# A change to a kernel

A Trainium2 kernel in Tile. Each change is traced through the code before it is run; then its result is given, and at the end why.

## The inputs

From the reference program:

~~~python
D_MODEL = 1024
BATCH = 1
SEQ = 1024
DEPTH = 2
N_A = DEPTH // 2
N_B = DEPTH - N_A
MEM_LEN = 256
MEM_HEADS = 4
MEM_DH = D_MODEL // (2 * MEM_HEADS)
MEM_WIDTH = MEM_HEADS * MEM_DH
GLA_HEADS = 4
GLA_DV = D_MODEL // (2 * GLA_HEADS)
GLA_DK = GLA_DV // 2
GLA_QK = GLA_HEADS * GLA_DK
GLA_V = GLA_HEADS * GLA_DV
GLA_RANK = 16
GLA_TAU = 16.0
GLA_CHUNK = 64
NSA_HEADS = 8
NSA_GROUPS = 2
NSA_HPG = NSA_HEADS // NSA_GROUPS
NSA_DH = D_MODEL // (2 * NSA_HEADS)
NSA_WIDTH = NSA_HEADS * NSA_DH
KV_WIDTH = NSA_GROUPS * NSA_DH
CMP_BLOCK = 32
CMP_STRIDE = 16
CMP_HIDDEN = 256
SEL_BLOCK = 64
SEL_TOPN = 16
WINDOW = 512
Q_BLOCK = 128
FFN_DIM = ((8 * D_MODEL // 3 + 127) // 128) * 128
CONV_WIDTH = 3
EPS = 1e-6
A_PROJ = 2 * GLA_QK + 2 * GLA_V + GLA_RANK + MEM_WIDTH
B_PROJ = NSA_WIDTH + 3 * NSA_HEADS + MEM_WIDTH
SHARED_KV_PROJ = 6 * KV_WIDTH
kernel_name = 'yoco_gla_nsa_hybrid'
F32 = jnp.float32
~~~

The reference program's inputs, by name, type and shape:

~~~text
x: float32 [1, 1024, 1024]
mem: float32 [1, 256, 1024]
g_mix: float32 [2, 1024]
g_ffn: float32 [2, 1024]
g_mem: float32 [2, 1024]
w_mem_kv: float32 [2, 1024, 1024]
w_up: float32 [2, 1024, 5632]
conv_w: float32 [2, 3, 2816]
conv_b: float32 [2, 2816]
w_down: float32 [2, 2816, 1024]
a_w_in: float32 [1, 1024, 2064]
a_w_alpha: float32 [1, 16, 256]
a_b_alpha: float32 [1, 256]
a_g_head: float32 [1, 128]
a_w_out: float32 [1, 1024, 1024]
g_kv: float32 [1024]
w_kv: float32 [1024, 768]
pe_k: float32 [32, 64]
pe_v: float32 [32, 64]
w_ck1: float32 [2048, 256]
w_ck2: float32 [256, 64]
w_cv1: float32 [2048, 256]
w_cv2: float32 [256, 64]
b_w_in: float32 [1, 1024, 1048]
b_w_out: float32 [1, 1024, 1024]
g_final: float32 [1024]
~~~

## The kernel

This version passes the check below. Parts that the changes do not touch are left out, as marked.

~~~python
from contextlib import ExitStack
import concourse.bass as bass
import concourse.tile as tile
from concourse import mybir
from concourse._compat import with_exitstack
F32 = mybir.dt.float32
F32R = mybir.dt.float32r
U8 = mybir.dt.uint8
AF = mybir.ActivationFunctionType
ALU = mybir.AluOpType
AX = mybir.AxisListType
P = 128
# ... lines 13 to 19 left out
LEVELS = (64, 32, 16, 8, 4, 2, 1)
# ... lines 21 to 27 left out
def kernel_body(
# ... lines 29 to 39 left out
    a_w: bass.AP,
    a_wv: bass.AP,
    a_walr: bass.AP,
    w_alpha: bass.AP,
    a_wo: bass.AP,
    kv_w: bass.AP,
    kv_v: bass.AP,
    pe: bass.AP,
    w_c1: bass.AP,
    w_c2: bass.AP,
    b_w: bass.AP,
    b_wo: bass.AP,
    out: bass.AP,
):
    nc = tc.nc
    cp = ctx.enter_context(tc.tile_pool(name="cp", bufs=1))
    wp = ctx.enter_context(tc.tile_pool(name="wp", bufs=1))
    sp = ctx.enter_context(tc.tile_pool(name="sp", bufs=4))
    pp = ctx.enter_context(tc.tile_pool(name="pp", bufs=8, space=bass.MemoryType.PSUM))
    dp = ctx.enter_context(tc.tile_pool(name="dp", bufs=1, space=bass.MemoryType.DRAM))
    count = [0]
    def nm(s):
        count[0] += 1
        return f"{s}_{count[0]}"
    def U(dt=F32, s="u"):
        return wp.tile([P, HT], dt, tag="u", name=nm(s), bufs=14)
    def V(dt=F32, s="v"):
        return wp.tile([P, 2 * HT], dt, tag="v", name=nm(s), bufs=32)
    def PS(s="ps"):
        return pp.tile([P, HT], F32, tag="ps", name=nm(s))
    def S(shape, dt=F32, s="s", bufs=4):
        return sp.tile(list(shape), dt, tag=s, name=nm(s), bufs=bufs)
    def f(t):
        return t.bitcast(F32)
    def hs(half):
        return slice(half * HT, (half + 1) * HT)
    def blend(*gens):
        live = [[0.0, total, g] for g, total in gens]
        while live:
            it = min(live, key=lambda e: e[0] / e[1])
            try:
                y = next(it[2])
            except StopIteration:
                live.remove(it)
                continue
            it[0] += y
            yield y
    def weave(*gens):
        drain(blend(*gens))
    def later(t, g):
        yield t
        yield from g
    def drain(g):
        for _ in g:
            pass
    def take(g, n):
        for _, y in zip(range(n), g):
            yield y
    mm = nc.tensor.matmul
    cs = cp.tile([P, C_ALL], F32, name="cs")
    idu = cp.tile([P, 2 * P], F32, name="idu")
    ident = idu[:, K_ID : K_ID + P]
    umat = idu[:, K_U : K_U + P]
    ones = U(s="ones")
    nc.vector.memset(ones[:, :P], 1.0 / D)
    nc.vector.memset(ones[:, P : 2 * P], 1.0 / P)
    on_dr, on_hr = (cp.tile([P, P], F32R, name=s) for s in ("on_dr", "on_hr"))
    for t, c in ((on_dr, 0), (on_hr, P)):
        nc.gpsimd.tensor_copy(t, ones[:, c : c + P])
    on_d = f(on_dr)
    epsc = cp.tile([P, 1], F32, name="epsc")
    nc.vector.memset(epsc, EPS)
    onec = cp.tile([P, 1], F32, name="onec")
    nc.vector.memset(onec, 1.0)
    LN_EXP = "natural_log_exp_and_others"
    nc.scalar.preload_act_table_set(LN_EXP)
    def follow(n, after, reason):
        tc.add_manual_dep(
            n.ins,
            after.ins.name,
            mybir.DependencyInfo(mybir.DependencyClass.NoSync, mybir.DependencyReason.DATA),
# ... lines 121 to 127 stand in the diff
    def col(c):
        return cs[:, c : c + 1]
    def wrl(s, n=1024):
        return wp.tile([P, n], F32R, tag="wrl", name=nm(s), bufs=6)
    def wraw(src, n=1024, s="w", gain=None):
        raw = wp.tile([P, n], F32, tag="raw", name=nm(s), bufs=4)
        nc.sync.dma_start(raw, src)
        if gain is not None:
            scaled(raw, *gain)
        return raw
    def scaled(raw, c, k, eng=None):
        rv = raw.rearrange("p (k c) -> p k c", k=k)
        g = cs[:, c : c + k].unsqueeze(2).broadcast_to(list(rv.shape))
        (eng or nc.vector).tensor_tensor(rv, rv, g, ALU.mult)
    def wload(src, n=1024, s="w", gain=None):
        return wsplit(wraw(src, n, s, gain), n, s)
    def wsplit(raw, n=1024, s="w"):
        wr, wl = wrl(s + "r", n), wrl(s + "l", n)
        split_act[0] = nc.scalar.activation(wr, raw, AF.Copy)
        split_low[0] = nc.vector.tensor_tensor(wl, raw, f(wr), ALU.subtract)
        return wr, wl
    split_act = [None]
    split_low = [None]
    down_act = [None]
    def kc(t):
        return t.rearrange("p (k c) -> p k c", k=KT)
    def wtile(src, s="w", gain=None, eng=None):
        wr, wl = wload(src, n=src.shape[-1], s=s, gain=None if gain is None else (gain, KT, eng))
        return tuple(t.rearrange("p (k c) -> p k c", c=P) for t in (wr, wl))
    def projg(ps, w, h):
        wr, wl = w
        n = len(h)
        for k in range(n):
            hr, hl = h[k]
            mm(ps, wr[:, k, :], hr, start=(k == 0), stop=False)
            mm(ps, wr[:, k, :], hl, start=False, stop=False)
            mm(ps, wl[:, k, :], hr, start=False, stop=(k == n - 1))
            if k % 2 == 1:
                yield 1.3
    def proj(ps, w, h):
        drain(projg(ps, w, h))
    def ahead_of(makers):
        nxt = makers[0]()
        for make in makers[1:] + [lambda: None]:
            now, nxt = nxt, make()
            yield now
    def packed(src, n, s, gain=None, eng=None):
        raw = S([P, 256], s="praw", bufs=1)[:, : KT * n]
        (eng or nc.gpsimd).dma_start(raw, src)
        if gain is not None:
            scaled(raw, gain, KT)
        w = wrl(s)
        nc.gpsimd.memset(f(w), 0.0)
        rv = raw.rearrange("p (k c) -> p k c", k=KT)
        wv = kc(w)
        nc.scalar.activation(wv[:, :, 0:n], rv, AF.Copy)
        nc.vector.tensor_tensor(wv[:, :, 32 : 32 + n], rv, f(w).rearrange("p (k c) -> p k c", k=KT)[:, :, 0:n], ALU.subtract)
        return wv
    def packed_proj(ps, w, h):
        for k in range(KT):
            hr, hl = h[k]
            mm(ps, w[:, k, :], hr, start=(k == 0), stop=False)
            mm(ps, w[:, k, :], hl, start=False, stop=(k == KT - 1))
    def rl_into(r, l, src, scale=None, chain=None):
        if scale is None:
            a = nc.scalar.activation(r, src, AF.Copy)
            b = nc.vector.tensor_tensor(l, src, f(r), ALU.subtract)
        else:
            a = nc.scalar.activation(r, src, AF.Copy, scale=scale)
            b = nc.vector.scalar_tensor_tensor(l, src, scale, f(r), ALU.mult, ALU.subtract)
        if chain is not None:
            for n, op in enumerate((a, b)):
                if chain[n] is not None:
                    follow(op, chain[n], "order")
                chain[n] = op
        return a
    def rl(src, scale=None, s="rl"):
        t = V(F32R, s)
        r, l = t[:, :HT], t[:, HT:]
        rl_into(r, l, src, scale)
        return r, l
    root = [None]
    def inv_rms(ms, n, y=None, a=None):
        y = U(s="rs") if y is None else y
        a = U(s="rt") if a is None else a
# ... lines 213 to 215 left out
        nc.vector.scalar_tensor_tensor(a[:, :n], ms, EPS, a[:, :n], ALU.add, ALU.mult)
        nc.vector.tensor_scalar(a[:, :n], a[:, :n], -0.5, 1.5, ALU.mult, ALU.add)
        nc.vector.tensor_tensor(y[:, :n], y[:, :n], a[:, :n], ALU.mult)
        return y
    class Norm:
# ... lines 221 to 225 left out
        def square(self, xt, s):
            t = U(s=s)[:, : self.w]
            a = nc.scalar.activation(t, xt, AF.Square)
            if self.past is not None:
                follow(a, self.past, "order")
            return t
        def add(self, xt):
            j = self.n % 2
            self.n += 1
            if self.acc[j] is None:
# ... lines 236 to 267 left out
    def gained(get, rs, gc, h, odd=(1, 3, 5, 7)):
        for k in range(KT):
            hf = U(s="hf")
            eng = nc.gpsimd if k in odd else nc.vector
            eng.tensor_tensor(hf, get(k), rs, ALU.mult)
            h.append(rl(hf, None if gc is None else col(gc + k), s="h"))
            yield 1.0
    def normed(norm, get, gc, h):
        yield from gained(get, norm.done(), gc, h)
    def reload(src, half, eng=None):
        def get(k):
            t = U(s="xre")
            (eng or nc.sync).dma_start(t, src[k, :, hs(half)])
            return t
        return get
    class MemKV:
        def __init__(self, l):
            self.l = l
        def load(self, eng):
            self.w0 = wraw(w_mk[self.l, 0], s="wmk")
            if self.l == 0:
                self.xm = [U(s="mem") for _ in range(4)]
            else:
                two = [V(s="mem") for _ in range(2)]
# ... lines 292 to 297 left out
        def prepare(self):
            M = 256
            for j in range(4):
                t = V(F32R, "mh")
                for i in range(2):
                    c = col(C_MEM + 8 * self.l + 2 * j + i)
                    r, lo = t[:, i * M : (i + 1) * M], t[:, HT + i * M : HT + (i + 1) * M]
                    rl_into(r, lo, self.xm[j][:, i * M : (i + 1) * M], c)
# ... lines 306 to 326 left out
        def project(self):
# ... lines 328 to 331 left out
            for j in range(2):
                ps = PS("mk")
                pk.append(ps)
                for i in range(2):
                    w = tuple(kc(t) for t in wsplit(self.w0, s="wmk")) if i + j == 0 else wtile(w_mk[l, 2 * j + i], "wmk")
# ... lines 337 to 343 left out
            for j in range(2):
                t = U(s="mkf")
                nc.vector.tensor_tensor(
                    t.rearrange("p (i m) -> p i m", i=2), pk[j].rearrange("p (i m) -> p i m", i=2), rsb, ALU.mult
                )
                self.K.append(rl(t, s="mK"))
            pv = [PS("mv") for _ in range(2)]
            for k2 in range(4):
                wr, wl = wload(w_mv[l, k2], s="wmv")
                for i in range(2):
                    k = 2 * k2 + i
# ... lines 355 to 373 left out
    class MemHead:
        def __init__(self, mkv, hd, half):
            self.mkv, self.hd, self.half = mkv, hd, half
        def query(self, w, h, rs):
# ... lines 378 to 380 left out
            nc.vector.scalar_tensor_tensor(t, pq, -(P**-0.5), rs, ALU.mult, ALU.mult)
# ... lines 382 to 384 left out
            rl_into(*self.q, t, None, ends)
            query_low.append(ends[1])
        def scores(self):
# ... lines 388 to 418 left out
            for t in range(4):
                sl = slice(t * M, (t + 1) * M)
                nc.vector.tensor_scalar(pt[:, sl], pt[:, sl], rc[:, t : t + 1], None, ALU.mult)
# ... lines 422 to 444 left out
    class Attend:
        def __init__(self, n):
            self.heads = []
            order = [("scores", 0), ("scores", 1)]
            for i in range(n):
                order.append(("turn", i))
                if i + 2 < n:
                    order += [("scores", i + 2), ("value", i)]
            self.order = order + [("value", i) for i in range(n - 2, n)]
        def step(self):
            if self.order and self.order[0][1] < len(self.heads):
                what, i = self.order.pop(0)
                getattr(self.heads[i], what)()
        def rest(self):
            while self.order:
                self.step()
                yield 1.2
    def mem_query(mkv, jobs, att, rs, gain=None):
        tiles = ahead_of([lambda wsrc=wsrc: wtile(wsrc, "wmq", gain) for _, wsrc, _ in jobs])
        for (hd, _, hh), w in zip(jobs, tiles):
# ... lines 465 to 468 left out
    def beside(dense, att, first, every):
        for n, y in enumerate(dense):
            yield y
            if n >= first and (n - first) % every == 0 and att.order:
# ... lines 473 to 475 left out
    def om_prep(half, om, have=()):
        get = reload(om_d, half)
        for k in range(KT):
            om.append(rl(have[k] if k < len(have) else get(k), s="om"))
            yield 1.0
    def out_proj(wsrc, half, xsrc, norm, om):
        def weight(m):
            w = wtile(wsrc[m], "wo")
            if wsrc is a_wo and half == 0 and m == 1:
                follow(split_low[0], query_low[6], "order")
            return w
        for m, w in enumerate(ahead_of([lambda m=m: weight(m) for m in range(KT)])):
            if xs[m] is None:
# ... lines 489 to 491 left out
            ps = PS("op")
            yield from projg(ps, w, om)
            nc.vector.tensor_tensor(xv, ps, xv, ALU.add)
            norm.add(xv)
            nc.scalar.dma_start(x_r[m, :, hs(half)], xv)
    def second_half(op, wsrc, xsrc, nn, gc):
        om = []
        def prep():
            yield 6.0
            yield from om_prep(1, om)
        weave((op, 5.2 * KT), (prep(), 10.0 + 6.0))
        B = {}
        weave(
            (out_proj(wsrc, 1, xsrc, nn[1], om), 41.0),
            (blocks0(nn[0], gc, B), 20.0),
        )
        return B, blocks1(nn[1], gc, B)
    def scaled_x(half, rs, gc, ks_):
        for k in ks_:
            xv = xs[k][:, hs(half)]
            nc.vector.scalar_tensor_tensor(xv, xv, col(gc + k), rs, ALU.mult, ALU.mult)
    def blocks0(norm, gc, B):
        yield 4.0
        rs = norm.done(True)
        yield 1.0
        for r, ks_ in ((1, (0, 1, 2, 3)), (2, (4, 5, 6, 7))):
            B[r] = []
            for k in ks_:
                scaled_x(0, rs, gc, (k,))
                B[r].append(rl(xs[k][:, hs(0)], s="B"))
                yield 2.0
    def blocks1(norm, gc, B):
        rs = norm.done()
        yield "norm"
        lo, hi = xs[:4], xs[4:]
        a, b = hs(0), hs(1)
        tt = nc.vector.tensor_tensor
        for r in (7, 6, 5, 4, 3):
            B[r] = []
        for j in range(4):
            scaled_x(1, rs, gc, (j, 4 + j))
            nc.sync.dma_start(h_d[j], hi[j][:, b])
            tt(lo[j][:, b], hi[j][:, b], lo[j][:, b], ALU.subtract)
            tt(lo[j][:, a], lo[j][:, b], lo[j][:, a], ALU.add)
            B[6].append(rl(lo[j][:, a], s="B"))
        for j in range(4):
            B[7].append(rl(lo[j][:, b], s="B"))
        past = yield "67"
        for j in range(4):
            for op in (
                tt(lo[j][:, b], hi[j][:, b], lo[j][:, a], ALU.subtract),
                tt(hi[j][:, a], hi[j][:, a], lo[j][:, a], ALU.subtract),
            ):
                follow(op, past, "order")
            B[5].append(rl(lo[j][:, b], s="B"))
        yield "5"
        for j in range(4):
            B[4].append(rl(hi[j][:, a], s="B"))
        yield "4"
        for j in range(4):
            t = U(s="hre")
            nc.sync.dma_start(t, h_d[j])
            B[3].append(rl(t, s="B"))
        yield "3"
    wal = cp.tile([65, 256], F32, name="wal")
    umask = cp.tile([P, len(LEVELS), 64], U8, name="umask")
    ind = cp.tile([P, 2], F32, name="ind")
    nc.vector.memset(ind, 0.0)
    for p in range(2):
        nc.vector.memset(ind[p * 64 : p * 64 + 64, p : p + 1], 1.0)
    head_gain = cp.tile([P, 1], F32, name="head_gain")
    def mix_a():
        mkv = MemKV(0)
        state = [None]
        def stats(half, h=None):
            n = Norm()
            chain = [None, None]
            tvs = []
            if half == 0:
                cg = S([P, KT], s="cg", bufs=1)
# ... lines 572 to 586 stand in the diff
            for k2, tv in enumerate(tvs):
                for i in range(2):
                    if h is not None:
                        k = 2 * k2 + i
# ... lines 591 to 598 stand in the diff
                    n.past = split_act[0]
                for i in range(2):
                    n.add(tv[:, i, :])
                    yield 0.5
            yield 2.0
            rs[half] = n.done(half == 1)
            rst[half] = n.by_token()
            yield 1.0
        def second_x(h):
            get = reload(x, 1, nc.gpsimd)
            for k in range(KT):
                h.append(rl(get(k), col(C_MIX + k), s="h"))
                yield 1.0
        def qkv_a(half, h, eng=None):
            kt, qt = V(s="gk"), V(s="gq")
            def evac(ps, q, hp):
                t = (kt, qt)[q]
                src, sc = (a.rearrange("p (c t) -> p c t", c=4) for a in (ps, rs[half]))
                dst = t.rearrange("p (c h t) -> p c h t", c=4, h=2)[:, :, hp, :]
                nc.vector.scalar_tensor_tensor(dst, src, (1.0, 0.125)[q], sc, ALU.mult, ALU.mult)
            late = []
            if w0:
                ws = [tuple(kc(t) for t in w) for w in w0]
                pair = [PS("qk") for _ in range(2)]
                for steps in (((0, 0), (1, 0)), ((0, 1), (1, 1))) + tuple(((k, 0), (k, 1)) for k in range(2, KT)):
                    for k, m in steps:
                        hr, hl = h[k]
                        wr, wl = ws[m]
                        mm(pair[m], wr[:, k, :], hr, start=(k == 0), stop=False)
                        mm(pair[m], wr[:, k, :], hl, start=False, stop=False)
                        mm(pair[m], wl[:, k, :], hr, start=False, stop=(k == KT - 1))
                    yield 1.3
                late += [(pair[m], 0, m) for m in range(2)]
            for q in range(1 if w0 else 0, 2):
                for hp in range(2):
                    w = wtile(a_w[2 * (1 - q) + hp], "wqk")
                    ps = PS("qk")
                    yield from projg(ps, w, h)
                    late.append((ps, q, hp))
                    if len(late) > 1 and rs[half] is not None:
                        evac(*late.pop(0))
            while late:
                evac(*late.pop(0))
            wq = packed(a_walr, 16, "walr", eng=eng)
            pa = PS("alr")
            packed_proj(pa, wq, h)
            aT = U(s="aT")
            nc.vector.tensor_tensor(aT[0:64, :], pa[0:64, :], rs[half][0:64, :], ALU.mult)
            nc.gpsimd.memset(aT[64:65, :], 1.0)
            yield 3.5
            g = gla(half, kt, qt, vts[half], aT, srs[half])
            self_out.append(g)
            yield from blend((values(half, h), 21.0), (take(g, (0, 9)[half]), 6.0))
        def values(half, h):
            pv = [PS("gv") for _ in range(4)]
            for k2 in range(4):
                wr, wl = wload(a_wv[k2], s="wv")
                for i in range(2):
                    k = 2 * k2 + i
                    r = wr[:, hs(i)]
                    lo = wl[:, hs(i)]
                    for c in range(4):
                        hr, hl = h[k][0][:, c * P : (c + 1) * P], h[k][1][:, c * P : (c + 1) * P]
                        mm(pv[c], hr, r, start=(k == 0), stop=False)
                        mm(pv[c], hr, lo, start=False, stop=False)
                        mm(pv[c], hl, r, start=False, stop=(k == KT - 1))
                        for _ in range(2):
                            if between:
                                between.pop(0)()
                    if half == 1:
                        yield 2.6
                if half == 0:
                    yield 5.2
            for c2 in range(2):
                v = V(s="vt")
                for i in range(2):
                    c = 2 * c2 + i
                    nc.scalar.activation(v[:, hs(i)], pv[c], AF.Copy, scale=rst[half][:, c : c + 1])
                    vts[half].append(v[:, hs(i)])
        def gate_weight(half, r):
            w = wtile(a_w[4 + r], "wr")
            if half == 0 and r == 0:
                gate_low[0] = split_low[0]
                for op in third_level:
                    follow(op, gate_low[0], "order")
            return w
        def gate_gen(half, h, sr, w0=None):
            srv = [V(s="sr") for _ in range(2)]
            def weight(r):
                return w0 if r == 0 and w0 is not None else gate_weight(half, r)
            for r, w in enumerate(ahead_of([lambda r=r: weight(r) for r in range(4)])):
# ... lines 690 to 692 left out
                nc.vector.tensor_tensor(s, ps, rs[half], ALU.mult)
# ... lines 694 to 697 left out
        gate_low, third_level = [None], []
        between = []
        def blocks(t, n):
            return t.rearrange("p (k n) -> p k n", n=n)
        def gla(half, kt, qt, vt, aT, sr):
            if half == 0:
                nc.vector.tensor_scalar(head_gain, col(C_HEAD), -0.5, None, ALU.mult)
            A = [V(s="A") for _ in range(2)]
            qk = V(s="gqk")
            nc.vector.tensor_tensor(qk, kt, qt, ALU.mult)
            la = V(s="la")
            e = V(s="ge")
            pd = None
            def sums(o):
                mm(pd[:, 2 * o : 2 * o + 2], qk[:, o * P : (o + 1) * P], ind, start=True, stop=True)
            def diagonal():
                dd = S([P, 16], s="dd", bufs=2)
                nc.scalar.activation(dd, pd[:, 0:16], AF.Copy)
                for j in range(2):
                    nc.vector.tensor_tensor(
                        blocks(A[j], P),
                        ident.unsqueeze(1).broadcast_to([P, 8, P]),
                        dd[:, 8 * j : 8 * j + 8].unsqueeze(2).broadcast_to([P, 8, P]),
                        ALU.mult,
                    )
            for j in range(2):
                pz = PS("z")
                for c in range(2):
                    o = (2 * j + c) * P
                    mm(pz[:, c * 256 : (c + 1) * 256], aT[0:65, o : o + P], wal, start=True, stop=True)
                ej = e[:, hs(j)]
                nc.scalar.activation(ej, pz, AF.Abs)
                nc.scalar.activation(ej, ej, AF.Exp, scale=-1.0)
                nc.scalar.activation(ej, ej, AF.Ln, bias=onec)
                nc.vector.scalar_tensor_tensor(la[:, hs(j)], pz, 0.0, ej, ALU.min, ALU.subtract)
                if half == 1 and j == 1:
                    pd = PS("diag")
                    between.extend([lambda o=o: sums(o) for o in range(8)])
                yield (0.9, (0.05, 0.75)[j])[half]
            if half == 0:
                pd = PS("diag")
                for o in range(8):
                    sums(o)
                diagonal()
                yield 0.9
            else:
                while between:
                    yield 0.1
            b = V(s="b")
            for j in range(2):
                pb = PS("b")
                for i in range(4):
                    o = j * HT + i * P
                    mm(pb[:, i * P : (i + 1) * P], la[:, o : o + P], umat, start=True, stop=True)
                nc.scalar.activation(b[:, hs(j)], pb, AF.Copy)
                if half == 1 and j == 1:
                    diagonal()
                yield (0.9, (0.05, 0.75)[j])[half]
            def lev(L):
                d = V(s="dec")
                bv = b.rearrange("p (k u l) -> p k u l", u=2, l=L)
                dv = d.rearrange("p (k u l) -> p k u l", u=2, l=L)
                n = 2 * HT // (2 * L)
                end = bv[:, :, 0, L - 1 : L].broadcast_to([P, n, L])
                two = [
                    nc.vector.tensor_tensor(dv[:, :, 0, :], end, bv[:, :, 0, :], ALU.subtract),
                    nc.vector.tensor_tensor(dv[:, :, 1, :], bv[:, :, 1, :], end, ALU.subtract),
                ]
                if half == 0 and L == LEVELS[2]:
                    third_level.extend(two)
                    if gate_low[0] is not None:
                        for op in two:
                            follow(op, gate_low[0], "order")
                nc.scalar.activation(d, d, AF.Exp)
                z = V(s="z")
                nc.gpsimd.memset(z, 0.0)
                tv = kt.rearrange("p (k u l) -> p k u l", u=2, l=L)
                nc.vector.tensor_tensor(dv[:, :, 0, :], dv[:, :, 0, :], tv[:, :, 0, :], ALU.mult)
                for p in range(2):
                    pr = slice(p * 64, p * 64 + 64)
# ... lines 778 to 784 stand in the diff
            for n, L in enumerate(LEVELS):
                if n + 2 < len(LEVELS):
                    ready.append(lev(LEVELS[n + 2]))
                d, z = ready[n]
                pl = [PS("lev") for _ in range(2)]
                for j in range(2):
                    for i in range(4):
                        o = 4 * j + i
                        mm(
                            pl[j][:, i * P : (i + 1) * P],
                            d[:, o * P : (o + 1) * P],
                            z[:, o, :],
                            start=True,
                            stop=True,
                        )
                    late = A[j].rearrange("p (h k u l) -> p h k u l", h=8, u=2, l=L)[:, :, :, 1, :]
                    got = pl[j].rearrange("p (h k l) -> p h k l", h=8, l=L)
                    if L >= 32:
                        for k in range(64 // L):
                            rows = slice(2 * L * k, 2 * L * k + L)
                            nc.scalar.activation(late[rows, :, k, :], got[rows, :, k, :], AF.Copy)
                    else:
                        mask = umask[:, n].rearrange("p (k l) -> p k l", l=L)
                        nc.vector.copy_predicated(late, mask.unsqueeze(1).broadcast_to([P, 8, 64 // L, L]), got)
                    yield 0.9
            qe = V(s="qe")
            nc.scalar.activation(qe, b, AF.Exp)
            dl = S([P, 8], s="dl", bufs=2)
            nc.vector.tensor_copy(dl, blocks(qe, P)[:, :, P - 1])
            nc.vector.tensor_tensor(qe, qe, qt, ALU.mult)
            kd = V(s="kd")
            end = blocks(b, P)[:, :, P - 1 : P].broadcast_to([P, 8, P])
            nc.vector.tensor_tensor(blocks(kd, P), end, blocks(b, P), ALU.subtract)
            nc.scalar.activation(kd, kd, AF.Exp)
            nc.vector.tensor_tensor(kd, kd, kt, ALU.mult)
            kT = V(s="kT")
            for j in range(2):
                pk = PS("kdT")
                for i in range(4):
                    o = j * HT + i * P
                    nc.tensor.transpose(pk[:, i * P : (i + 1) * P], kd[:, o : o + P], ident)
                nc.scalar.activation(kT[:, hs(j)], pk, AF.Copy)
                yield 0.5
            for j in range(2):
                po = [PS("go") for _ in range(2)]
                for c2 in range(2):
                    c = 2 * j + c2
                    last = half == 1 and c == 3
                    first = state[0] is None
                    v = vt[c]
                    if not last:
                        pst = PS("st")
                        for hp in range(2):
                            o = c * 256 + hp * P
                            mm(
                                pst[:, hp * 256 : (hp + 1) * 256],
                                kT[:, o : o + P],
                                v[:, hp * 256 : (hp + 1) * 256],
                                start=True,
                                stop=True,
                            )
                        new = S([P, 3 * P], s="state", bufs=2)[:, : 2 * P].rearrange("p (a b) -> p a b", a=2)
                        for hp in range(2):
                            for p in range(2):
                                pr = slice(p * 64, p * 64 + 64)
                                add = pst[pr, hp * 256 + p * P : hp * 256 + (p + 1) * P]
                                if first:
                                    nc.vector.tensor_copy(new[pr, hp, :], add)
                                else:
                                    nc.vector.scalar_tensor_tensor(
                                        new[pr, hp, :],
                                        state[0][pr, hp, :],
                                        dl[pr, 2 * c + hp : 2 * c + hp + 1],
                                        add,
                                        ALU.mult,
                                        ALU.add,
                                    )
                    def decayed(hp, begin):
                        for p in range(2):
                            o = c * 256 + hp * P
# ... lines 865 to 890 left out
                ob = [U(s="gob") for _ in range(2)]
                for p in range(2):
                    nc.scalar.activation(ob[p], po[p], AF.Copy)
                sqs = [U(s="gsq") for _ in range(2)]
                parts = []
                for p in range(2):
                    nc.scalar.activation(sqs[p], ob[p], AF.Square)
                    parts.append(rl(sqs[p], s="gsp"))
                yield 0.9
                for p in range(2):
                    sq = sqs[p]
                    ms = PS("gms")
                    for k, part in enumerate(parts[p]):
# ... lines 904 to 909 left out
                    nc.vector.scalar_tensor_tensor(sq, ms, EPS, sq, ALU.add, ALU.mult)
                    nc.vector.scalar_tensor_tensor(a, sq, 3.0, a, ALU.subtract, ALU.mult)
                    nc.vector.scalar_tensor_tensor(a, ob[p], head_gain, a, ALU.mult, ALU.mult)
                    for hp in range(2):
# ... lines 914 to 916 left out
                        nc.vector.tensor_tensor(av, av, sv, ALU.mult)
# ... lines 918 to 926 left out
        w0 = []
# ... lines 928 to 932 left out
        for to, src in ((cs, cst), (idu, kst[:, : 2 * P]), (wal, w_alpha), (mf[:, :448], msk)):
            nc.sync.dma_start(to, src)
        nc.gpsimd.tensor_copy(umask, mf[:, :448].rearrange("p (l u) -> p l u", u=64))
        w0.clear()
# ... lines 937 to 941 left out
        for half in range(2):
            def fill():
                jobs = [(hd, a_w[8 + hd], [(half, h[half])]) for hd in range(4)]
# ... lines 945 to 970 left out
    def ffn(l, blocks_, after):
# ... lines 972 to 974 left out
        nn = [Norm(w) for _, w in ends]
        silu = [None]
        ring = {}
        def slot(what, n, make):
            if what not in ring:
                ring[what] = [make() for _ in range(n)]
# ... lines 981 to 984 left out
        def either(n):
            if "A" not in ring:
                ring["A"] = [(V(F32R, "Ah"), V(F32R, "Al")) for _ in range(2)]
            return ring["A"][n]
        def raws():
            return [wp.tile([P, 1024], F32, tag="raw", name=nm("wu"), bufs=4) for _ in range(2)]
        class Up:
# ... lines 992 to 995 left out
            def load(self, k=None):
                if k is None:
                    self.load(0)
                    k = 1
                if k == 0:
                    self.raw = slot("raw", 2, raws)
# ... lines 1002 to 1004 left out
            def split(self, keys, src, hi, lo, past=None):
                a = nc.scalar.activation(hi, src, AF.Copy)
                b = nc.vector.tensor_tensor(lo, src, f(hi), ALU.subtract)
                if past is not None:
                    follow(a, past[0], "order")
                    follow(b, past[1], "order")
# ... lines 1011 to 1034 left out
            def product(self, ps, r, first, stop, behind=None):
                hi, lo = self.A[r]
                for j in range(4):
# ... lines 1038 to 1040 left out
                    if j == 0 and behind is not None:
                        follow(m, behind, "order")
# ... lines 1043 to 1093 left out
            def p4(self):
# ... lines 1095 to 1101 left out
                self.ended = nc.vector.tensor_tensor(self.c[0], self.c[0], self.t, ALU.mult)
                self.stored = self.store("B11" if self.mate is None else "B21", self.c[0])
# ... lines 1104 to 1106 left out
            def taps(self, src, edge, past=None):
# ... lines 1108 to 1110 left out
                for tap, sh in ((1, 1), (0, 2)):
                    op = nc.vector.scalar_tensor_tensor(
                        c[:, sh:], src[:, : HT - sh], col(cw + tap), c[:, sh:], ALU.mult, ALU.add
                    )
                    if past is not None:
                        follow(op, past, "order")
                    if edge is not None:
                        nc.vector.scalar_tensor_tensor(
                            c[:, :sh], edge[:, 2 - sh :], col(cw + tap), c[:, :sh], ALU.mult, ALU.add
# ... lines 1120 to 1125 left out
            def act0(self):
                self.act(0)
                self.acted = silu[0]
                follow(self.acted, root[0], "table")
            def act(self, half):
                silu[0] = nc.scalar.activation(self.c[half], self.c[half], AF.Silu)
            def end(self):
                self.c.append(self.taps(self.q, self.edge))
                self.act(1)
                nc.vector.tensor_tensor(self.c[1], self.c[1], self.up, ALU.mult)
            def mixed(self):
                def tt(past, *a):
                    op = nc.vector.tensor_tensor(*a)
                    if past is not None:
                        follow(op, past, "order")
                if self.mate is None:
# ... lines 1142 to 1172 left out
        def ahead(then, after):
            if after is not None:
                after.load(1)
            if then is not None and then.early:
                then.again()
        def run(u, last, then, after):
            nxt = [then] if then is not None else []
            u.p6()
            if after is not None:
# ... lines 1182 to 1212 left out
            if then is not None and then.s1 is None and not then.early:
# ... lines 1214 to 1217 left out
        order = []
        for i in range(2, PRE):
            order += [us[PRE + i - 2], us[i]]
        order += us[2 * PRE - 2 :] + [None]
        pair = us[:2]
        seq = pair + order[:-1]
# ... lines 1224 to 1246 left out
        then = order[0]
        each(order[:2], "load")
# ... lines 1249 to 1256 left out
        for u, then, after_ in zip(order, order[1:], order[2:] + [None]):
# ... lines 1258 to 1270 left out
        def fetch(i, to, src):
            d = nc.sync.dma_start(to, src)
            follow(d, prior[0] if i != 2 else us[-1].stored, "order")
# ... lines 1274 to 1288 left out
        def operand(i):
# ... lines 1290 to 1294 left out
            made = None
# ... lines 1296 to 1306 left out
            if r == 6:
                made = s2_()
            elif r == 7 and not soon:
                made = s3_()
            elif r == 5 and not soon:
                made = s1_again()
# ... lines 1313 to 1320 left out
            src = {4: a22, 6: a22, 2: a12, 3: a12}.get(r)
            if src is None:
                src = a21 if r == 7 else a11
            for t, ring_, k in ((src, a_ring, na), (raw_ring[i % AHEAD], b_ring, nb)):
# ... lines 1325 to 1327 left out
                made = made or b
                out_.append(w)
            if prior[1] is not None:
                follow(made, prior[1], "order")
# ... lines 1332 to 1341 left out
        def fetch_x(half, ks_):
            for k in ks_:
                if xs[k] is None:
# ... lines 1345 to 1381 left out
        def product(i, ps, ms, c=slice(0, HT), stop=False):
# ... lines 1383 to 1394 left out
        def down():
# ... lines 1396 to 1409 left out
            for i, (p, n) in enumerate(steps):
# ... lines 1411 to 1418 left out
                if n == 0 and r not in (2, 3):
                    ps[which] = [PS("dn") for _ in range(4)]
# ... lines 1421 to 1440 left out
            for t0, w in segs_:
                c = slice(t0, t0 + w)
# ... lines 1443 to 1481 left out
    def mix_b(second, h, rs, rst):
# ... lines 1483 to 1490 left out
        ckt = [[V(s="ck") for _ in range(2)] for _ in range(2)]
# ... lines 1492 to 1494 left out
        def comp_in(kind, half, ps):
            t = U(s="kcs")
            nc.vector.tensor_tensor(t, ps, rs[half], ALU.mult)
            pv = t.rearrange("p (m j) -> p j m", j=16)
            for jh in range(2):
                ck = ckt[kind][jh].rearrange("p (j g n) -> p j g n", j=8, g=2)
                js = slice(8 * jh, 8 * jh + 8)
                m0 = 1 - half
                for g in range(2):
                    gr = slice(g * 64, g * 64 + 64)
# ... lines 1505 to 1511 left out
        for kind in range(2):
            wkc.append(wtile(kv_w[kind], "wkc", G_KV, nc.gpsimd))
            follow(split_act[0], down_act[0], "order")
# ... lines 1515 to 1527 left out
        hid = [S([P, 3 * P], s="state", bufs=2)[:, : 2 * P].rearrange("p (a b) -> p a b", a=2) for _ in range(2)]
        rows = [slice(0, 64), slice(64, 128)]
        kr = [[V(F32R, "kr") for _ in range(2)] for _ in range(2)]
        kl = [[V(F32R, "kl") for _ in range(2)] for _ in range(2)]
        def keys(kind):
            def evac(half, pk):
                ps = U(s="ksf")
                nc.vector.tensor_tensor(ps, pk, rs[half], ALU.mult)
# ... lines 1536 to 1546 left out
        def compress():
            for kind in range(2):
                ph = [PS("hid") for _ in range(2)]
# ... lines 1550 to 1564 left out
        def mem_all():
# ... lines 1566 to 1568 left out
            while len(att.order) > 3:
# ... lines 1570 to 1573 left out
        cw = [S([P, 2 * W], F32R, s="state", bufs=2).rearrange("p (j w) -> p j w", j=2) for _ in range(2)]
# ... lines 1575 to 1600 left out
        q2 = [[None, None] for _ in range(4)]
        late_split = []
        def queries(m):
            def evac(half, pq):
                ps = U(s="qf")
                nc.vector.tensor_tensor(ps, pq, rs[half], ALU.mult)
                t = q2[m][half] = V(F32R, "q2")
                def split(g):
# ... lines 1609 to 1611 left out
                    nc.vector.scalar_tensor_tensor(t[b, hs(g)], ps[a, :], sc, f(t)[a, hs(g)], ALU.mult, ALU.subtract)
# ... lines 1613 to 1623 left out
        def values(half, cs_):
            pv = [PS("nv") for _ in cs_]
            NG = 256 + 24
            for k2 in range(4):
                raw = wraw(kv_v[k2], 2 * NG, "wnv")
                eng = nc.gpsimd if half else nc.vector
                rv = raw[:, : 2 * NG].rearrange("p (i c) -> p i c", i=2)
                for c0, c1, gain in ((0, 256, G_KV), (256, NG, G_B)):
                    part = rv[:, :, c0:c1]
                    g = cs[:, gain + 2 * k2 : gain + 2 * k2 + 2].unsqueeze(2).broadcast_to([P, 2, c1 - c0])
                    eng.tensor_tensor(part, part, g, ALU.mult)
                wr, wl = wsplit(raw[:, : 2 * NG], 2 * NG, "wnv")
                for i in range(2):
                    k = 2 * k2 + i
# ... lines 1638 to 1646 left out
            for ps, c in zip(pv, cs_):
                if val[half] is None:
# ... lines 1649 to 1651 left out
                nc.vector.tensor_scalar(ope[:, 4 * half + c, :], ps[:, 256:NG], tok, -87.0, ALU.mult, ALU.max)
# ... lines 1653 to 1668 left out
        class Unit:
# ... lines 1670 to 1678 left out
            def first(self, before=None):
# ... lines 1680 to 1689 left out
                for i in range(2):
# ... lines 1691 to 1703 left out
                    for br, (t, n, banks) in enumerate(((ss, qt + 1, [[w * P] for w in split_keys(qt + 1)]), (sw, nw, near))):
# ... lines 1705 to 1711 left out
                        for pi, bank in enumerate(banks):
# ... lines 1713 to 1732 left out
                            if nbank >= 2:
                                step = next(owed, None)
                                if nbank == 2 and step is not None:
                                    follow(step, met, "order")
# ... lines 1737 to 1744 left out
            def factors(self):
# ... lines 1746 to 1750 left out
                met = nc.vector.scalar_tensor_tensor(rcf, smf, 1e-30, ope[:, qt, 6 * u : 6 * u + 6], ALU.max, ALU.mult)
                nc.vector.reciprocal(rcf, rcf)
                yield met
                for i in range(2):
                    ss, sw = self.sc[i]
                    comp = self.sc[0][1][:, self.oc + 64 * i : self.oc + 64 * i + ncmp]
                    for br, src in ((1, ss[:, : (qt + 1) * P]), (2, sw[:, : nw * P]), (0, comp)):
                        if br == 0 or (br == 2 and i == 1 and qt >= 4):
                            nc.gpsimd.tensor_scalar(src, src, rc[:, i, br : br + 1], None, ALU.mult)
                        elif br == 2 and i == 0:
                            nc.scalar.activation(src, src, AF.Copy, scale=rc[:, i, br : br + 1])
                        else:
                            nc.vector.tensor_scalar(src, src, rc[:, i, br : br + 1], None, ALU.mult)
# ... lines 1764 to 1785 left out
            def third(self):
# ... lines 1787 to 1790 left out
                for n, (pf, c, br, k) in enumerate(items):
                    for i in range(2):
# ... lines 1793 to 1805 left out
                        if n < 2:
                            follow(m, self.turned, "order")
# ... lines 1808 to 1821 left out
        for i in range(n + 2):
# ... lines 1823 to 1844 left out
            if i == n - 1:
                get = reload(om_d, 0)
                ready = [get(k) for k in range(4)]
# ... lines 1848 to 1853 left out
    def finish(seg, rs):
        t0, w = seg
        for k in range(KT):
# ... lines 1857 to 1859 left out
            nc.vector.scalar_tensor_tensor(o[:, k % 2], xv, col(C_FIN + k), rs, ALU.mult, ALU.mult)
# ... lines 1861 to 1869 left out
    def closed(o, k0, seg, rs, parts=(0, 2), past=None):
        for k in parts:
            part = o[:, k : k + 2]
            m = nc.vector.tensor_tensor(part, part, rs.unsqueeze(1).broadcast_to(list(part.shape)), ALU.mult)
            if past is not None:
                follow(m, past, "order")
# ... lines 1876 to 1898 left out
def _layout(a):
# ... lines 1900 to 1906 left out
    def cols(v):
# ... lines 1908 to 1913 left out
    cst[:, C_MIX : C_MIX + 16] = cols(a["g_mix"])
    cst[:, C_FFN : C_FFN + 16] = cols(a["g_ffn"])
    cst[:, C_MEM : C_MEM + 16] = cols(a["g_mem"])
    cst[:, C_KV : C_KV + 8] = cols(a["g_kv"])
    cst[:, C_FIN : C_FIN + 8] = cols(a["g_final"])
    cst[:, C_HEAD] = a["a_g_head"][0]
    cst[:, C_CW:C_CB] = a["conv_w"].reshape(2, 3, NF, P).transpose(3, 0, 2, 1).reshape(P, -1)
    cst[:, C_CB:C_ALL] = cols(a["conv_b"])
# ... lines 1922 to 1933 left out
    msk = np.zeros((P, len(LEVELS), 64), f32)
    u = np.arange(64)[None, :]
    for n, L in enumerate(LEVELS):
        msk[:, n] = (q // (2 * L) == u // L) & (q % (2 * L) < L)
# ... lines 1938 to 1943 left out
    i["a_w"] = mt(np.concatenate([w[:, 0:512], w[:, 1024:1536], w[:, 1552:2064]], axis=1))
# ... lines 1945 to 1989 left out
~~~

## The check

Each version is built for the chip and then run in the instruction-level simulator with its race detector on. The run must end, and the outputs must be finite and agree with the reference within bounds. A version can fail by a data race, a semaphore race, a deadlock, NaN or inf, wrong values, a read of memory that it has not written, or a refusal by the build. The simulator fills memory that was never written with NaN and refuses most reads of bytes that still belong to an earlier tile. Tile gives a tile its slot at its first write; tiles of one tag take their slots in the order in which the code first writes them, while other ready work may be reordered; a deadlock over slots is found when the kernel is built.

## Change 1, to the kernel above

~~~diff
--- before.py
+++ after.py
@@ -121,7 +121,7 @@
             reason=reason,
         )
     warm = PS("warm")
-    for _ in range(13):
+    for _ in range(11):
         mm(warm[:, :P], ones[:, :P], ones[:, :P], start=True, stop=True)
     def back_to_exp(after):
         follow(nc.scalar.preload_act_table_set(LN_EXP), after, "table")
@@ -572,15 +572,16 @@
                 nc.scalar.dma_start(cg, cst[:, C_MIX : C_MIX + KT])
                 raws = [wp.tile([P, 1024], F32, tag="raw", name=nm("wqk"), bufs=4) for _ in range(2)]
                 w0.extend((wrl("wqkr"), wrl("wqkl")) for _ in range(2))
-                parts = {0: [(0, 0)], 1: [(1, 0)], 3: [(0, 1)], 4: [(1, 1)]}
+                parts = {0: [(0, 0, 2)], 1: [(1, 0, 2)], 2: [(0, 2, 4)], 3: [(1, 2, 4), (0, 4, 8)], 4: [(1, 4, 8)]}
             for k2 in range(4):
                 t = V(s="x0")
                 tv = t.rearrange("p (k t) -> p k t", k=2)
                 if half == 0:
                     for i in range(2):
                         nc.sync.dma_start(tv[:, i, :], x[2 * k2 + i, :, hs(half)])
-                        for m, j in parts.get(2 * k2 + i, []):
-                            nc.sync.dma_start(raws[m][:, hs(j)], a_w[2 + m, :, hs(j)])
+                        for m, c0, c1 in parts.get(2 * k2 + i, []):
+                            cols = slice(c0 * P, c1 * P)
+                            nc.sync.dma_start(raws[m][:, cols], a_w[2 + m, :, cols])
                 else:
                     nc.gpsimd.dma_start(tv, x[2 * k2 : 2 * k2 + 2, :, hs(half)].rearrange("k p t -> p k t"))
                 tvs.append(tv)
@@ -591,8 +592,9 @@
                         t = V(F32R, "h")
                         h.append((t[:, :HT], t[:, HT:]))
                         n.past = rl_into(*h[-1], tv[:, i, :], cg[:, k : k + 1], chain)
-                        for m, j in parts.get(k, []):
-                            rl_into(w0[m][0][:, hs(j)], w0[m][1][:, hs(j)], raws[m][:, hs(j)], None, chain)
+                        for m, c0, c1 in parts.get(k, []):
+                            cols = slice(c0 * P, c1 * P)
+                            rl_into(w0[m][0][:, cols], w0[m][1][:, cols], raws[m][:, cols], None, chain)
                         yield 1.0
             for k2, tv in enumerate(tvs):
                 if half == 0:
@@ -778,7 +780,11 @@
                     zv = z[pr].rearrange("p (o q k l) -> p o q k l", q=2, k=64 // L, l=L)[:, :, p]
                     d5 = d[pr].rearrange("p (o k u l) -> p o k u l", o=8, u=2, l=L)[:, :, :, 1, :]
                     q5 = qt[pr].rearrange("p (o k u l) -> p o k u l", o=8, u=2, l=L)[:, :, :, 1, :]
-                    (nc.gpsimd if p > half else nc.vector).tensor_tensor(zv, d5, q5, ALU.mult)
+                    made = (nc.gpsimd if p > half else nc.vector).tensor_tensor(zv, d5, q5, ALU.mult)
+                    if half == 0 and p == 0 and L == LEVELS[1]:
+                        third_level.append(made)
+                        if gate_low[0] is not None:
+                            follow(made, gate_low[0], "order")
                 return d, z.rearrange("p (o q) -> p o q", o=8)
             ready = [lev(LEVELS[0]), lev(LEVELS[1])]
             yield (0.9, 0.3)[half]
~~~

### Trace

**Step 1. Hunks in order.**
- Warm-up loop: `range(13)` becomes `range(11)`. It touches the PSUM tile `warm` (tag "ps") and reads `ones[:, :P]`.
- `parts`: two 512-column pieces per weight become three pieces, given as (m, c0, c1) in blocks of 128 columns.
- Loads: `raws[m][:, cols]` (tag "raw") is read from `a_w[2 + m, :, cols]` on the sync queue.
- Splits: `rl_into` on the same `cols` of `w0[m][0]`, `w0[m][1]` (tag "wrl") and `raws[m]`, in `chain`.
- `lev`: the `z` product is now named `made`. For half 0, p 0, L 32 it joins `third_level` and may receive a NoSync edge to `gate_low[0]`.

**Step 2. Warm-up.** Each trip is `mm(warm[:, :P], ones[:, :P], ones[:, :P], start=True, stop=True)`, so each overwrites the same 128 columns. Eleven writes leave what thirteen leave. The region and the first write of the tile stay the same. Only the time for which the array is kept busy changes.

**Step 3. Do the pieces cover the weights?** For m = 0 they are blocks 0-2 at k=0, 2-4 at k=2 and 4-8 at k=3. For m = 1 they are 0-2 at k=1, 2-4 at k=3 and 4-8 at k=4. In columns each weight gets 0:256, 256:512 and 512:1024, which is 1024 with no gap or overlap. The load and split loops read the same dictionary through `.get(2 * k2 + i, [])` and `.get(k, [])`, with k = 2*k2 + i. At k=3 the list holds two tuples, and both loops unpack three names. `cols` is a local slice here; the function of that name lives in `_layout`, a different scope.

**Step 4. Is every split fed by its own load?** First trip: x block 0 goes to `tv[:, 0, :]`, then `raws[0][:, 0:256]` is loaded; the split reads exactly `raws[0][:, 0:256]`. At k=3, `raws[1][:, 256:512]` and `raws[0][:, 512:1024]` are loaded, then split. Last trip with a piece: k=4, `raws[1][:, 512:1024]`. Loads are traced before their splits, so a read after write is tracked on each. The Trainium skill's DMA page says that DMAs on one queue may complete out of order and that only the full semaphore shows landed data; nothing here leans on queue order, because each split waits on the DMA whose bytes it reads.

**Step 5. Slots and chain.** The first write of `raws[0]` is still at k=0 and that of `raws[1]` at k=1. The "wrl" order is w0[0] high and low, then w0[1] high and low, as at first touch. No tile is added. The chain on ScalarE runs h0, w0a, h1, w1a, h2, w0b, h3, w1b, w0c, h4, w1c, h5 to h7; VectorE has the same order of lows. Each entry needs an earlier or own load, so no entry waits on a later one. `n.past` still takes the return for h, not for a weight. Operands are fp32 in SBUF with an F32R output for the high part and the same engines, at starts that are multiples of 1024 bytes.

**Step 6. Does a projection read a block before its split is traced?** `qkv_a` reads `wr[:, k, :]` for m = 0 at k 0 and 1, then m = 1 at k 0 and 1: both are in the first pieces, 0:256. At the step for k=2 both weights are read at columns 256:384. For m = 1 that block is now split in the stats trip k=3, where formerly trip 1 had covered it. If `qkv_a` were traced strictly between stats trips 2 and 3, the matmul would read unwritten F32R bytes. At k=3 both pieces exist after trip 3, and at k=4 after trip 4. So the one exposed point is m = 1, k=2, needing one trip of lead.

The lines that drive `stats(0, ...)` against `qkv_a(0, ...)` are left out. The printed text shows that all eight h trips come before the `n.add` trips, and that `rs[half]` may still be None when `late` is filled, which suggests an overlap somewhere in `stats`. An overlap only after the eight h trips would give that too. Step weights of 1.3 against 1.0, with the first projection step already needing `h[1]`, make a lead of exactly zero beyond `h[2]` a narrow case. This stays open as a possible read of unwritten data, not shown.

If the trace has a lead, the k=2, m=1 matmuls simply wait for the k=3 split. That split does not need those matmuls, so the wait ends.

**Step 7. Which engine is `made` on?** For half 0, p 0: `p > half` is 0 > 0, false, so it is VectorE. `gate_low[0] = split_low[0]` is `nc.vector.tensor_tensor`. A NoSync edge between instructions on one engine is an order on one queue and replaces no semaphore for data. The data edges of `made` (reads `d`, `qt`, writes `z` after the gpsimd memset) are tracked as before. For p 1 the product is on gpsimd and gets no edge. The op and its operands do not change.

**Step 8. Can the edge close a cycle?** Two cases exist. If `gate_weight(0, 0)` is traced before `lev(LEVELS[1])`, then `gate_low[0]` is set and the edge points back, which cannot loop through later work by data edges alone. If it comes later, `for op in third_level` gives `made` a forward edge. `made` feeds level 1's matmuls, so the two `pl` tiles of level 1 and every later "ps" tile must wait for `gate_low`.

What `gate_low` needs is the raw load, the ScalarE high split and free slots of "raw" (4) and "wrl" (6, three weights). A deadlock needs one of those slots held by a projection whose PSUM tile is first written after level 1's. When gates directly follow `values(0, h)`, the slot comes from the second of four wv weights, whose matmuls on `pv` precede all levels. The passing code already holds level 2's decay ops, and with them the first write of the next "v" tile, behind the same `gate_low`; the new part is only level 1's product and its PSUM pair. Later "ps" tiles from a fill could matter only if three more weights were consumed there before the gate. The fill order is left out, so this is narrow but not closed by a printed line.

**Step 9. VectorE neighbours.** Before `made` comes `dv[:, :, 0, :]` times `tv`, after it the next level's two subtractions, which already had the same edge. Level 0's product is not held, so level 0's matmuls and copies can proceed. `third_level` now mixes L=32 and L=16 entries; its only printed use is the `follow` loop, which accepts any instruction handle on VectorE.

**Step 10. Weighing.** No printed line shows a fault. The riskiest new access is the k=2 read of `w0[1]` at columns 256:384; its split `rl_into(w0[m][0][:, cols], ...)` at k=3 covers it, provided the driver runs that trip first. Next is the forward edge on `made`, a possible slot deadlock if weights queue differently. Values are unchanged throughout, since splitting is elementwise and the accumulation order on each bank stays the same. The forecast is that the version will pass, with those two places as the remaining doubt.

Verdict before the run: it passes the check (chance of passing: 81 in 100).

### Result

The version passed the check.

## Why change 1 passed

A near version read memory that it had not written, or went out of bounds:

~~~text
RuntimeError: Attempt to read data for sbuf tensor wqkr_6_112 (id: 20) accessed memory that's uninitialized
~~~

From that version to this one:

~~~diff
--- before.py
+++ after.py
@@ -573,5 +573,5 @@
                 raws = [wp.tile([P, 1024], F32, tag="raw", name=nm("wqk"), bufs=4) for _ in range(2)]
                 w0.extend((wrl("wqkr"), wrl("wqkl")) for _ in range(2))
-                parts = {0: [(0, 0, 2)], 1: [(1, 0, 2)], 2: [(0, 2, 4)], 3: [(1, 2, 4)], 4: [(0, 4, 8)], 5: [(1, 4, 8)]}
+                parts = {0: [(0, 0, 2)], 1: [(1, 0, 2)], 2: [(0, 2, 4)], 3: [(1, 2, 4), (0, 4, 8)], 4: [(1, 4, 8)]}
             for k2 in range(4):
                 t = V(s="x0")
@@ -580,5 +580,5 @@
                     for i in range(2):
                         nc.sync.dma_start(tv[:, i, :], x[2 * k2 + i, :, hs(half)])
-                        for m, c0, c1 in parts.get(2 * k2 + i + (k2 > 1), []):
+                        for m, c0, c1 in parts.get(2 * k2 + i, []):
                             cols = slice(c0 * P, c1 * P)
                             nc.sync.dma_start(raws[m][:, cols], a_w[2 + m, :, cols])
@@ -593,5 +593,5 @@
                         h.append((t[:, :HT], t[:, HT:]))
                         n.past = rl_into(*h[-1], tv[:, i, :], cg[:, k : k + 1], chain)
-                        for m, c0, c1 in parts.get(k + (k > 3), []):
+                        for m, c0, c1 in parts.get(k, []):
                             cols = slice(c0 * P, c1 * P)
                             rl_into(w0[m][0][:, cols], w0[m][1][:, cols], raws[m][:, cols], None, chain)
~~~

The weak place is whether each 128-column block of the two first weights is loaded and split before `qkv_a` reads `wr[:, k, :]`. Here the `parts` dictionary has keys 0 to 4, and both loops look it up with the plain block number: `parts.get(2 * k2 + i, [])` and `parts.get(k, [])`. Every key is visited, so each weight gets columns 0:256, 256:512 and 512:1024.

The near version had six keys and shifted lookups. For blocks 0 to 3 the keys were 0 to 3, but `2 * k2 + i + (k2 > 1)` turned blocks 4 to 7 into keys 5 to 8, and `k + (k > 3)` did the same. Key 4, which held `(0, 4, 8)`, was never looked up. So `raws[0]`, `w0[0][0]` and `w0[0][1]` had nothing written in 512:1024. The message names `wqkr_6_112`, a high-part tile; it is likely `w0[0][0]`, read by the `m` = 0 matmul at `k` = 4.

This version puts `(0, 4, 8)` under key 3 and drops the shift. The rule comes from the code and the message: a tile's bytes need a traced write before a matmul reads them.

On a chip. No chip run of this version is shown, and a pass in the simulator leaves that open.

The trace in hindsight. Step 3 decided it: it enumerated the pieces and matched both lookups, the very thing the near version broke. Step 6 says that "the k=2, m=1 matmuls simply wait for the k=3 split" only for a trace that has the lead, and with that condition it is true. A matmul traced before that split has no read-after-write dependency on it; it would read unwritten columns 256:384, as the same step said earlier. The pass settles that doubt for this driver order, and settles the slot deadlock feared in step 8, since the build finished. Both doubts rested on left-out lines, the driver of `stats` and the fill order. The recounts of pieces, the chain order and the six "wrl" slots hold.

To carry over. When a weight's load and split are cut into pieces keyed by loop index, enumerate the keys each lookup really produces, check that every piece is visited in both loops, and check that each is split before the first matmul on its block is traced.
